# A change to a kernel

A Trainium2 kernel in raw Bass. Each change is traced through the code before it is run; then its result is given, and at the end why.

## The inputs

From the reference program:

~~~python
D_MODEL = 1024
BATCH = 1
SEQ = 1024
DEPTH = 1
GRID_W = 64
D_MIX = D_MODEL
D_ATTN = D_MIX // 2
D_FOUR = D_MIX - D_ATTN
N_HEADS_A = 8
HEAD_DIM = D_ATTN // N_HEADS_A
WIN_H = 8
WIN_W = 16
N_FOUR_GROUPS = 8
FOUR_GROUP_DIM = D_FOUR // N_FOUR_GROUPS
D_PROJ = 3 * D_ATTN + D_FOUR
N_EXPERT_GROUPS = 4
EXPERTS_PER_GROUP = 8
N_EXPERTS = N_EXPERT_GROUPS * EXPERTS_PER_GROUP
TOP_K_FINE = 2
D_EXPERT = D_MODEL // 4
RMS_EPS = 1e-6
kernel_name = "hymba_natten_fnet_hiermoe_encoder"
_drawn_inputs = setup_inputs
def setup_inputs(seed: int = 0) -> dict:
    key = jax.random.key(seed)
    ks = jax.random.split(key, 18)
    f32 = jnp.float32
    nrm = lambda k, shape, s: jax.random.normal(k, shape, f32) * s
    gain = lambda k, shape: 1.0 + 0.05 * jax.random.normal(k, shape, f32)
    return {
        "x": jax.random.normal(ks[0], (BATCH, SEQ, D_MODEL), f32),
        "norm_mix": gain(ks[1], (DEPTH, D_MODEL)),
        "w_in": nrm(ks[2], (DEPTH, D_MODEL, D_PROJ), D_MODEL ** -0.5),
        "rpb": nrm(ks[3], (DEPTH, N_HEADS_A, 2 * WIN_H - 1, 2 * WIN_W - 1), 0.5),
        "w_four": nrm(ks[4], (DEPTH, N_FOUR_GROUPS, FOUR_GROUP_DIM, FOUR_GROUP_DIM), FOUR_GROUP_DIM ** -0.5),
        "b_four": nrm(ks[5], (DEPTH, D_FOUR), 0.02),
        "g_attn_out": gain(ks[6], (DEPTH, D_ATTN)),
        "g_four_out": gain(ks[7], (DEPTH, D_FOUR)),
        "w_out": nrm(ks[8], (DEPTH, D_MIX, D_MODEL), D_MIX ** -0.5),
        "norm_moe": gain(ks[9], (DEPTH, D_MODEL)),
        "w_router_coarse": nrm(ks[10], (DEPTH, D_MODEL, N_EXPERT_GROUPS), D_MODEL ** -0.5),
        "b_router_coarse": nrm(ks[11], (DEPTH, N_EXPERT_GROUPS), 0.01),
        "w_router_fine": nrm(ks[12], (DEPTH, D_MODEL, N_EXPERTS), D_MODEL ** -0.5),
        "b_router_fine": nrm(ks[13], (DEPTH, N_EXPERTS), 0.01),
        "w_gate": nrm(ks[14], (DEPTH, N_EXPERTS, D_MODEL, D_EXPERT), D_MODEL ** -0.5),
        "w_up": nrm(ks[15], (DEPTH, N_EXPERTS, D_MODEL, D_EXPERT), D_MODEL ** -0.5),
        "w_down": nrm(ks[16], (DEPTH, N_EXPERTS, D_EXPERT, D_MODEL), D_EXPERT ** -0.5),
        "norm_final": gain(ks[17], (D_MODEL,)),
    }
def setup_inputs(seed=0):
    import zlib
    import numpy as np
    out = dict(_drawn_inputs(seed))
    spreads = {}
    factors = {'b_router_coarse': 13.188, 'b_router_fine': 4.128}
    for name, (base, spread) in spreads.items():
        noise = np.random.default_rng([zlib.crc32(name.encode()), seed]).standard_normal(out[name].shape)
        drawn = base * np.exp(spread * noise) if base else spread * noise
        out[name] = __import__('jax').numpy.asarray(drawn.astype(out[name].dtype))
    for name, factor in factors.items():
        out[name] = (out[name] * factor).astype(out[name].dtype)
    return out
~~~

## The kernel

This version passes the check below. Parts that the changes do not touch are left out, as marked.

~~~python
import concourse.bass as bass
import concourse.mybir as mybir
import numpy as np
from contextlib import ExitStack
P = 128
T, D = 1024, 1024
NT, KD = T // P, D // P
GRID_W, ROWS = 64, 16
HEADS, DH = 8, 64
WIN_H, WIN_W = 8, 16
DM = 512
NC = DM // P
# ... lines 13 to 19 left out
NG, NF = 4, 32
EPG = NF // NG
FE = 256
# ... lines 23 to 28 stand in the diff
RPB_PAD = 160
RPB_N = HEADS * RPB_R * RPB_C
Z0 = (RPB_R // 2 - 4) * RPB_C - 1
# ... lines 32 to 37 left out
def constants():
# ... lines 39 to 55 left out
    small[:, C_IOTA4:C_IOTA4 + NG] = np.arange(NG)
# ... lines 57 to 75 left out
def build(nc, io, out):
    f32, f32r, bf16 = mybir.dt.float32, mybir.dt.float32r, mybir.dt.bfloat16
    i32, u32 = mybir.dt.int32, mybir.dt.uint32
# ... lines 79 to 81 left out
    hn_dram = nc.dram_tensor("hn_rows", (T, D), f32).ap()
# ... lines 83 to 86 left out
    w_gate = io["w_gate"].rearrange("o e (k p) n -> p (o e) k n", p=P)
    w_up = io["w_up"].rearrange("o e (k p) n -> p (o e) k n", p=P)
    w_down = io["w_down"].rearrange("o e (k p) n -> p (o e) k n", p=P)
# ... lines 90 to 95 left out
    def at(name, kb, shape, dtype=f32):
        return nc.alloc_sbuf_tensor_at(name, shape, dtype, offset=BASE + int(kb * 32) * 32)
    def sem(name):
        return ctx.enter_context(nc.semaphore(name))
    with ctx:
# ... lines 101 to 110 left out
        xT_hi = at("xT_hi", 4, [P, KD, T], f32r)
        xT_lo = at("xT_lo", 36, [P, KD, T], f32r)
        x_in = at("x_in", 68, [P, NT, D])
        qT = at("qT", 68, [P, NC, T])
        kT = at("kT", 84, [P, NC, T])
        w_raw = at("w_raw", 100, [P, 2, KD, 256])
        w_hi = at("w_hi", 116, [P, 2, KD, 256], f32r)
        w_lo = at("w_lo", 132, [P, 2, KD, 256], f32r)
# ... lines 119 to 127 left out
        junk_x = at("junk_x", 165, [P, D])
# ... lines 129 to 151 left out
        wo_hi = [at("wo_hi0", 181, [P, KD, 512], f32r), at("wo_hi1", 4, [P, KD, 512], f32r)]
        wo_lo = [at("wo_lo0", 165, [P, KD, 512], f32r), at("wo_lo1", 20, [P, KD, 512], f32r)]
        mT_hi = at("mT_hi", 68, [P, KD, T], f32r)
        mT_lo = at("mT_lo", 100, [P, KD, T], f32r)
        h = at("h", 36, [P, NT, D])
        x_res = at("x_res", 132, [P, 4, 512])
        hn = at("hn", 140, [P, 2, D])
# ... lines 159 to 192 stand in the diff
        act_g = at("act_g", 148, [P, FE])
        hid = at("hid", 149, [P, FE])
        hidT_hi = at("hidT_hi", 150, [P, 2, P], f32r)
        hidT_lo = at("hidT_lo", 151, [P, 2, P], f32r)
# ... lines 197 to 203 stand in the diff
        idx_y = at("idx_y", 195.72, [P, 2, 1], u32)
        zero_i = at("zero_i", 195.75, [P, 1], u32)
# ... lines 206 to 216 stand in the diff
        w_loaded = [sem(f"w_loaded{i}") for i in range(2)]
        init_set, fill_set, rms_mid = (sem(n) for n in ("init_set", "fill_set", "rms_mid"))
        HALVES, ONES, WBD_ZERO, ZEROS, ODD_ZERO, TRI = 1, 2, 3, 4, 5, 7
        cols_tr, cols_set, m_done, m_set = (sem(n) for n in ("cols_tr", "cols_set", "m_done", "m_set"))
        x_sq, x_rs, x_scaled, x_tr, x_hi, x_lo = (sem(n) for n in ("x_sq", "x_rs", "x_scaled", "x_tr", "x_hi", "x_lo"))
        w_gained, w_hi_set, w_lo_set, proj_done, evac_act, evac_dve = (
            sem(n) for n in ("w_gained", "w_hi_set", "w_lo_set", "proj_done", "evac_act", "evac_dve"))
        v_stored = [sem(f"v_stored{i}") for i in range(4)]
        vk_in, rpb_mid, bias_in = (sem(n) for n in ("vk_in", "rpb_mid", "bias_in"))
        f1_done, f1_act, f1_dve, f2_done, f2_tmp, f2_dve, f_mid, f_mid_set, y_squared, y_summed, f_moved, f_rs = (
            sem(n) for n in ("f1_done", "f1_act", "f1_dve", "f2_done", "f2_tmp", "f2_dve", "f_mid", "f_mid_set", "y_squared", "y_summed", "f_moved", "f_rs"))
        bm_set, s_done, s_shift, p_set, p_tr, pT_act, pT_dve, pv_done = (
            sem(n) for n in ("bm_set", "s_done", "s_shift", "p_set", "p_tr", "pT_act", "pT_dve", "pv_done"))
        o_inv, o_normed, o_sq, o_rs, o_scaled, o_tr, oT_set = (
            sem(n) for n in ("o_inv", "o_normed", "o_sq", "o_rs", "o_scaled", "o_tr", "oT_set"))
        wo_loaded = [sem(f"wo_loaded{i}") for i in range(3)]
        wo_gained, wo_hi_set, wo_lo_set, m_hi_set, m_lo_set, wo_done, h_part, h_set = (
            sem(n) for n in ("wo_gained", "wo_hi_set", "wo_lo_set", "m_hi_set", "m_lo_set", "wo_done", "h_part", "h_set"))
        xr_loaded = [sem(f"xr_loaded{i}") for i in range(4)]
        gmoe_in, router_in, filled = (sem(n) for n in ("gmoe_in", "router_in", "filled"))
        h_sq, h_rs, hn_set, h_tr, hT_set, r_done = (sem(n) for n in ("h_sq", "h_rs", "hn_set", "h_tr", "hT_set", "r_done"))
        hn_stored = [sem(f"hn_stored{i}") for i in range(2)]
        rt, c_sub, c_exp, d_sub, d_exp, oh_set, rank_done, slots_set, vals_set, slots_scattered = (
            sem(n) for n in ("rt", "c_sub", "c_exp", "d_sub", "d_exp", "oh_set", "rank_done", "slots_set", "vals_set", "slots_scattered"))
        slots_loaded, xg_zero, most_set, gu_half, amid_done, amid_set = (
            sem(n) for n in ("slots_loaded", "xg_zero", "most_set", "gu_half", "amid_done", "amid_set"))
# ... lines 243 to 250 stand in the diff
        y_out = [sem(f"y_out{i}") for i in range(2)]
        xg_tr, xgT_hi_set, xgT_lo_set, gu_done, silu_set, hid_set, hid_tr, hidT_hi_set, hidT_lo_set, dn_done, y_set = (
            sem(n) for n in ("xg_tr", "xgT_hi_set", "xgT_lo_set", "gu_done", "silu_set", "hid_set", "hid_tr",
                             "hidT_hi_set", "hidT_lo_set", "dn_done", "y_set"))
        yp_loaded = x_loaded
        gfin_in, e_one, e_two, e_sq, e_rs, e_set = (sem(n) for n in ("gfin_in", "e_one", "e_two", "e_sq", "e_rs", "e_set"))
        out_stored = [sem(f"out_stored{i}") for i in range(4)]
# ... lines 258 to 261 left out
        for w, (kind, _) in enumerate(CHUNKS):
# ... lines 263 to 269 left out
        BY_ACT = [g for g, (_, kind, _, half) in enumerate(GROUPS) if kind in "qk" or (kind == "u" and half == 1)]
# ... lines 271 to 275 left out
        def wait_evacuated(eng, g):
            if g in BY_ACT:
                eng.wait_ge(evac_act, BY_ACT.index(g) + 1)
            else:
                eng.wait_ge(evac_dve, BY_DVE.index(g) + 1)
        QT = [(a, b) for a in range(2) for b in range(4)]
        M = len(QT) * HEADS
        def wait_pT(eng, m):
            eng.wait_ge(pT_dve if m % 2 else pT_act, m // 2 + 1)
# ... lines 285 to 289 left out
            return CHUNKS[w][1]
        def slot(p, k, d):
            return (p + d) % 2, k + (p + d) // 2
# ... lines 293 to 307 stand in the diff
            eng.wait_ge(most_set, 1)
            over = eng.value_load(most_i[0:1, 0:1])
            with eng.If(over > CAP):
                if before:
                    before()
                with eng.Fori(1, BLOCKS) as b:
                    expert_pass(eng, step, b)
            with eng.Else():
                eng.nop()
            eng.nop()
        @block.sync
        def _(sp):
            sp.dma_start(small[:], io["c_small"]).then_inc(consts_in, 16)
            sp.dma_start(slot_c[:], io["c_slots"]).then_inc(slotc_in, 16)
            for t in range(NT):
# ... lines 323 to 326 left out
                if t == 0:
                    for k, name in ((0, "norm_mix"), (8, "g_attn_out"), (12, "g_four_out"), (16, "b_four")):
                        src = io[name].rearrange("o (k p) -> (o k) p", p=P)
                        sp.dma_start(rows20[k:k + src.shape[0], :], src).then_inc(consts_in, 16)
            sp.wait_ge(init_set, WBD_ZERO)
            for g in range(FG):
                o = 64 * (g % 2)
                sp.dma_start(w_bd[o:o + 64, g // 2, o:o + 64], io["w_four"][0, g]).then_inc(wbd_in, 16)
            sp.dma_start(dft[:].rearrange("p a b c -> p (a b c)"), io["c_dft"]).then_inc(dft_in, 16)
            sp.dma_start(altrow[:], io["c_alt"]).then_inc(dft_in, 16)
            sp.wait_ge(init_set, ZEROS)
            rp = rpb_dram.ap()
            sp.dma_start(rp[:, RPB_PAD:RPB_PAD + RPB_N], io["rpb"].rearrange("o h a b -> o (h a b)")).then_inc(rpb_mid, 16)
# ... lines 340 to 355 left out
            for g in range(4):
                for j in range(4):
                    for lo_b, hi_b in ((0, 3), (1, 2)):
                        row = (4 * g + j) * GRID_W + COL_BASE[lo_b]
                        gap = COL_BASE[hi_b] - COL_BASE[lo_b]
                        src = bass.AP(v_dram.tensor, row * DM, [[DM, KC], [gap * DM, 2], [1, DM]])
# ... lines 362 to 364 left out
            for i in range(QR):
                src = bass.AP(rpb_dram, RPB_PAD + Z0 - RPB_C * i - (QC - 1), [[1, QC], [1, G_LEN]])
                sp.dma_start(bias_g[QC * i:QC * i + QC, :], src).then_inc(bias_in, 16)
            sp.dma_start(mask[:].rearrange("p a b -> p (a b)"), io["c_mask"]).then_inc(bias_in, 16)
            sp.wait_ge(f_rs, 1)
            def load_wo(i):
                n, c = i // KD, i % KD
# ... lines 372 to 379 left out
            for i in range(KD + 3):
# ... lines 381 to 383 left out
            for i in range(KD + 3, 2 * KD):
                load_xr(i - KD + 1)
                load_wo(i)
            sp.wait_ge(m_lo_set, NT)
            sp.dma_start(g_moe[:], io["norm_moe"].partition_broadcast(P).rearrange("p o n -> p (o n)")).then_inc(gmoe_in, 16)
            sp.dma_start(w_r[:, :, 0:NG], io["w_router_coarse"].rearrange("o (k p) n -> p (o k) n", p=P)).then_inc(router_in, 16)
            sp.dma_start(w_r[:, :, NG:], io["w_router_fine"].rearrange("o (k p) n -> p (o k) n", p=P)).then_inc(router_in, 16)
            sp.dma_start(b_r[:, 0:NG], io["b_router_coarse"].partition_broadcast(P).rearrange("p o n -> p (o n)")).then_inc(router_in, 16)
            sp.dma_start(b_r[:, NG:], io["b_router_fine"].partition_broadcast(P).rearrange("p o n -> p (o n)")).then_inc(router_in, 16)
# ... lines 393 to 395 left out
            for i in range(9, 2 * NT):
                load_xr(i)
                if i == 9:
                    sp.wait_ge(fill_set, 1)
                    sp.dma_start(slot_dram.rearrange("(p a) b -> p (a b)", p=P), fill[:]).then_inc(filled, 16)
                if i >= 12:
                    store_hn(i - 12)
# ... lines 403 to 441 stand in the diff
                sp.wait_ge(slots_scattered, 16 * 2 * NT)
                with sp.Fori(1, BLOCKS) as b:
                    sp.wait_ge(idxx_set, NF * b)
# ... lines 445 to 453 stand in the diff
                sp.wait_ge(y_out[0], 16 * NF // 2)
# ... lines 455 to 460 stand in the diff
            for i in range(4):
                sp.wait_ge(out_stored[i], 32)
            for i in range(2):
                sp.wait_ge(hn_stored[i], 64)
            sp.wait_ge(filled, 16)
        @block.scalar
        def _(act):
            def split_w_hi(w):
# ... lines 469 to 471 left out
                act.activation(w_hi[:, w % 2, :, :], w_raw[:, w % 2, :, :], ACT.Copy).then_inc(w_hi_set, 1)
# ... lines 473 to 481 left out
            for t in range(NT):
                if t + 2 < NT:
                    x_square(t + 2)
                for j in range(2):
                    act.wait_ge(x_tr, 2 * t + j + 1)
                    act.activation(xT_hi[:, 4 * j:4 * j + 4, t * P:(t + 1) * P], x_bank(t, j)[:, :].rearrange("p (k n) -> p k n", n=P),
                                   ACT.Copy).then_inc(x_hi, 1)
# ... lines 489 to 491 left out
            for g, (w, kind, s, half) in enumerate(GROUPS):
                if g in BY_ACT:
# ... lines 494 to 496 left out
                    if kind == "u":
                        if c >= 2:
                            wait_evacuated(act, u_group(c - 2, 0))
                        act.activation(u_top[:, c % 2, :], src, ACT.Copy).then_inc(evac_act, 1)
                    elif kind == "q":
                        dst = qT[:, c, 512 * half:512 * half + 512].rearrange("p (b i w) -> p i b w", b=4, i=QR)[:, :, :, ::-1]
                        act.activation(dst, src.rearrange("p (i b w) -> p i b w", i=QR, b=4), ACT.Copy, scale=-DH ** -0.5).then_inc(evac_act, 1)
                    else:
                        act.activation(kT[:, c, 512 * half:512 * half + 512], src, ACT.Copy).then_inc(evac_act, 1)
# ... lines 506 to 508 left out
                if g == 8:
                    act.wait_ge(m_done, 2)
                    for i in range(2):
                        act.activation(m_chan[:, i, :, :].rearrange("p c n -> p (c n)"), bank[6 + i][:, :], ACT.Copy).then_inc(m_set, 1)
            for i in range(4):
                act.wait_ge(f1_done, i + 1)
                act.activation(a_even[:, i, :], bank[4 + i][:, :], ACT.Copy).then_inc(f1_act, 1)
            act.wait_ge(amid_done, 1)
            act.activation(a_mid[:], bank[0][0:1, :], ACT.Copy).then_inc(amid_set, 1)
# ... lines 518 to 534 left out
            def o_scale(q):
                act.wait_ge(o_rs, q + 1)
                act.wait_ge(o_sq, q + 1)
                act.activation(o_sb[:, q % 2, :], o_sb[:, q % 2, :], ACT.Copy, scale=ss_o[:, q:q + 1]).then_inc(o_scaled, 1)
            def o_place(q):
# ... lines 540 to 542 left out
                act.activation(dst, bank[7][:, :].rearrange("p (c r w) -> p c r w", c=NC, w=QC)[:, :, :, ::-1], ACT.Copy).then_inc(oT_set, 1)
            def split_wo_hi(i):
                n, c = i // KD, i % KD
                act.wait_ge(wo_gained, i + 1)
                act.activation(wo_hi[n][:, c, :], wo_raw[:, i % 3, :], ACT.Copy).then_inc(wo_hi_set, 1)
            def pT_copy(m):
# ... lines 549 to 551 left out
                act.activation(pT[:, m % 2, :], bank[3 + m % 2][:, 0:NK], ACT.Copy).then_inc(pT_act, 1)
            for m in range(M):
# ... lines 554 to 572 left out
                if m >= 14 and m % 6 == 2 and (m - 14) // 6 < KD:
# ... lines 574 to 577 left out
            for t in range(NT):
                for j, src in ((0, oT), (1, yT)):
                    act.wait_ge(oT_set, 8)
                    act.activation(mT_hi[:, 4 * j:4 * j + 4, t * P:(t + 1) * P], src[:, :, t * P:(t + 1) * P], ACT.Copy).then_inc(m_hi_set, 1)
            for i in range(KD, 2 * KD):
                split_wo_hi(i)
            for t in range(NT + 1):
# ... lines 585 to 587 left out
                if t >= 1:
                    u = t - 1
                    act.wait_ge(h_tr, 2 * u + 1)
# ... lines 591 to 618 stand in the diff
                    act.wait_ge(gu_done, n)
# ... lines 620 to 638 stand in the diff
            act.activation(r8[:, 6, :], r8[:, 5, :], ACT.Exp).then_inc(d_exp, 1)
            all_blocks(act, step)
            for t in range(NT):
# ... lines 642 to 644 left out
                act.activation(junk_f[:], fin[:, t % 3, :], ACT.Square, accum_out=ss_e[:, t:t + 1]).then_inc(e_sq, 1)
        @block.vector
        def _(dve):
            def split_w_lo(w):
                dve.wait_ge(w_hi_set, w + 1)
                dve.tensor_tensor(w_lo[:, w % 2, :, :], w_raw[:, w % 2, :, :], w_hi[:, w % 2, :, :].bitcast(f32), ALU.subtract)\
# ... lines 651 to 661 left out
            for t in range(NT + 1):
# ... lines 663 to 667 left out
                if t:
                    u = t - 1
                    for j in range(2):
                        dve.wait_ge(x_hi, 2 * u + j + 1)
                        part = (slice(None), slice(4 * j, 4 * j + 4), slice(u * P, (u + 1) * P))
                        dve.tensor_tensor(xT_lo[part], x_bank(u, j)[:, :].rearrange("p (k n) -> p k n", n=P), xT_hi[part].bitcast(f32),
                                          ALU.subtract).then_inc(x_lo, 1)
            split_w_lo(1)
            for g, (w, kind, s, half) in enumerate(GROUPS):
                if g in BY_DVE:
                    dve.wait_ge(proj_done, g + 1)
                    src = bank[g % 4][:, :]
                    if kind == "u":
# ... lines 681 to 687 left out
                        dve.tensor_tensor(u_odd[:, c, 1:HALF], src[:, 1:HALF], rev, ALU.subtract).then_inc(evac_dve, 1)
# ... lines 689 to 734 left out
            def split_wo_lo(i):
                n, c = i // KD, i % KD
                dve.wait_ge(wo_hi_set, i + 1)
                dve.tensor_tensor(wo_lo[n][:, c, :], wo_raw[:, i % 3, :], wo_hi[n][:, c, :].bitcast(f32), ALU.subtract).then_inc(wo_lo_set, 1)
# ... lines 739 to 783 left out
            for t in range(NT + 1):
# ... lines 785 to 791 left out
                if t:
                    u = t - 1
                    dve.wait_ge(h_tr, 2 * u + 2)
                    if u >= 2:
                        dve.wait_ge(r_done, u - 1)
# ... lines 797 to 809 left out
            dve.wait_ge(r_done, NT)
# ... lines 811 to 813 left out
            link(dve.tensor_reduce(c_max, lg[:, :, 0:NG], AX.X, ALU.max))
            dve.tensor_tensor(c_d[:], lg[:, :, 0:NG], over_last(c_max, NG), ALU.subtract).then_inc(c_sub, 1)
            dve.wait_ge(c_sub, 1)
            link(dve.tensor_scalar(c_eq[:], c_d[:], 0.0, None, ALU.is_equal))
            link(dve.scalar_tensor_tensor(c_cand[:], c_eq[:], -100.0, over_tiles(small[:, C_IOTA4:C_IOTA4 + NG], NG), ALU.mult, ALU.add))
            link(dve.tensor_reduce(gi, c_cand[:], AX.X, ALU.min))
            link(dve.tensor_tensor(f_eq[:], over_tiles(grp, NF), over_last(gi, NF), ALU.is_equal))
            link(dve.tensor_scalar(f_eq[:], f_eq[:], -1.0, BIG, ALU.add, ALU.mult))
            link(dve.tensor_tensor(f_m[:], lg[:, :, NG:], f_eq[:], ALU.add))
# ... lines 823 to 832 left out
            dve.tensor_tensor(dm, m2, m1, ALU.subtract).then_inc(d_sub, 1)
            dve.wait_ge(rank_done, 1)
            ranks = bank[7][:, 0:NT * NF].rearrange("p (t n) -> p t n", n=NF)
            dve.tensor_tensor(pick[:, 0, :, :], ranks, oh1[:], ALU.mult)
            link(dve.tensor_tensor(pick[:, 1, :, :], ranks, oh2[:], ALU.mult))
            link(dve.tensor_reduce(r8[:, 10:12, :].rearrange("p c t -> p (c t)"), pick[:].rearrange("p c t n -> p (c t) n"), AX.X, ALU.add))
            dve.wait_ge(slotc_in, 16)
            for c in range(2):
                dve.tensor_tensor(in_slot[:, c, :, :], slot_c[:, S_SLOT:S_SLOT + P].unsqueeze(1).broadcast_to([P, NT, P]),
                                  over_last(r8[:, 10 + c, :], P), ALU.is_equal).then_inc(in_slot_set, 1)
            row, empty, y_row, wrap = (table[:, i, :] for i in range(4))
# ... lines 844 to 854 left out
            link(dve.tensor_reduce(gsum, c_e[:], AX.X, ALU.add))
# ... lines 856 to 860 left out
            def place_all():
                link(dve.tensor_copy(rank_i[:], ranks))
                link(dve.tensor_single_scalar(rank_i[:], rank_i[:], 7, ALU.arith_shift_right))
                link(dve.tensor_copy(rank_b[:], rank_i[:]))
                link(dve.scalar_tensor_tensor(rank[:], rank_b[:], float(NF * CAP - CAP), ranks, ALU.mult, ALU.add))
                link(dve.tensor_tensor(rank[:], rank[:], over_tiles(small[:, C_SLOT:C_SLOT + NF], NF), ALU.add))
                dve.tensor_tensor(pick[:, 0, :, :], rank[:], oh1[:], ALU.mult)
# ... lines 868 to 876 stand in the diff
                    dve.wait_ge(xgT_hi_set, 2 * n1 + j + 1)
                    dve.tensor_tensor(xgT_lo[:, 4 * j:4 * j + 4, :].rearrange("p k n -> p (k n)"), bank[2 + j][:, :],
                                      xgT_hi[:, 4 * j:4 * j + 4, :].rearrange("p k n -> p (k n)").bitcast(f32), ALU.subtract).then_inc(xgT_lo_set, 1)
            def y_rows_out(n2, p2, k2):
                dve.wait_ge(dn_done, n2 + 1)
# ... lines 882 to 892 stand in the diff
                    dve.wait_ge(silu_set, n)
                    ge(dve, hid_tr, n - 1)
                    dve.tensor_tensor(hid[:], act_g[:], bank[pp][:, FE:2 * FE], ALU.mult).then_inc(hid_set, 1)
                if l is None or l >= 2:
                    y_rows_out(n - 2, p, k - 1)
                if l != 0:
                    dve.wait_ge(hidT_hi_set, n)
# ... lines 900 to 914 stand in the diff
                        dve.wait_ge(e_set, t - 2)
                    dve.wait_ge(yp_loaded[t], 32)
                    dve.scalar_tensor_tensor(fin[:, t % 3, :], y_pair[:, t, 0, :], mix_w[:, 0, t:t + 1], h[:, t, :], ALU.mult, ALU.add).then_inc(e_one, 1)
                    dve.wait_ge(e_one, t + 1)
                    dve.scalar_tensor_tensor(fin[:, t % 3, :], y_pair[:, t, 1, :], mix_w[:, 1, t:t + 1], fin[:, t % 3, :], ALU.mult, ALU.add).then_inc(e_two, 1)
# ... lines 920 to 925 stand in the diff
        @block.gpsimd
        def _(pool):
            rms_count = [0]
# ... lines 929 to 935 left out
            def gain_w(w):
                pool.wait_ge(w_loaded[w % 2], 16 * (w // 2 + 1))
                pool.tensor_tensor(w_raw[:, w % 2, :, :], w_raw[:, w % 2, :, :], g_mix.unsqueeze(2).broadcast_to([P, KD, 256]), ALU.mult)\
# ... lines 939 to 946 left out
            for t in range(NT):
                rms(ss_x[:, t:t + 1], x_sq, t + 1, x_rs, D)
# ... lines 949 to 954 left out
            def gain_wo(i):
                n, c = i // KD, i % KD
# ... lines 957 to 959 left out
            for m in range(M):
# ... lines 961 to 965 left out
                view = bass.AP(bias_g, z, [[G_LEN, P], [RPB_C, KR], [1, KC]])
                pool.tensor_tensor(bm[:, m % 3, :].rearrange("p (r w) -> p r w", w=KC), mask[:, q, :].rearrange("p (r w) -> p r w", w=KC),
                                   view, ALU.subtract).then_inc(bm_set, 1)
# ... lines 969 to 972 left out
                if m >= 12 and m % 6 == 0 and (m - 12) // 6 < KD:
                    gain_wo((m - 12) // 6)
            rms(ss_o[:, 7:8], o_sq, 8, o_rs, DM)
            for i in range(KD, 2 * KD):
# ... lines 977 to 980 left out
            pool.iota(slot_val[:, :, :, 1], pattern=[[P, NT], [T, 2]], base=0, channel_multiplier=1).then_inc(vals_set, 1)
            for t in range(NT):
# ... lines 983 to 989 stand in the diff
            for c, one_hot in enumerate((oh1, oh2)):
                pool.tensor_scalar(sel[:, c, :, 0, :], one_hot[:], slot_c[:, S_ROW:S_ROW + 1], None, ALU.mult).then_inc(sel_set, 1)
                tiles = slot_c[:, S_TILE + c * NT:S_TILE + (c + 1) * NT].unsqueeze(2).broadcast_to([P, NT, NF])
                pool.tensor_tensor(sel[:, c, :, 1, :], one_hot[:], tiles, ALU.mult).then_inc(sel_set, 1)
            def scatter_slots():
                pool.wait_ge(filled, 16)
                pool.wait_ge(slots_set, 1)
                pool.wait_ge(vals_set, 3)
                for t in range(NT):
                    for c in range(2):
                        pool.indirect_dma_start(slot_dram, bass.IndirectOffsetOnAxis(ap=slot_of[:, c, t:t + 1], axis=0), slot_val[:, t, c, :], None)\
                            .then_inc(slots_scattered, 16)
            def gather(e2, n2, p2, k2):
# ... lines 1003 to 1005 left out
                pool.indirect_dma_start(xg[:, p2, :], None, hn_dram, bass.IndirectOffsetOnAxis(ap=idx_x[:, p2, :], axis=0),
                                        bounds_check=T - 1, oob_is_err=False).then_inc(xg_in[p2], 16)
            def scatter(e2, n2, p2, k2):
                pool.wait_ge(y_set, n2 + 1)
                ge(pool, y_out[p2], 16 * k2)
                pool.tensor_tensor(idx_y[:, p2, :], slot_all[:, e2, 1:2], zero_i[:], ALU.add).then_inc(idxy_set, 1)
                pool.wait_ge(idxy_set, n2 + 1)
# ... lines 1013 to 1019 stand in the diff
                        pool.wait_ge(vals_set, 1)
                    else:
                        pool.wait_ge(slots_loaded, n // NF * 16)
                    gather(e, n, p, k)
                    pn, kn = slot(p, k, 1)
                    gather(e + 1, n + 1, pn, kn)
                if l is None or l + 2 < NF:
                    pool.wait_ge(xg_tr, n + 1)
                    gather(e + 2, n + 2, p, k + 1)
                if l is None or l >= 2:
# ... lines 1030 to 1036 stand in the diff
            pool.wait_ge(xg_zero, 1)
            for i in range(2):
                pool.wait_ge(hn_stored[i], 64)
            all_blocks(pool, step, scatter_slots)
            for t in range(NT):
                rms(ss_e[:, t:t + 1], e_sq, t + 1, e_rs, D)
        @block.tensor
        def _(pe):
# ... lines 1045 to 1059 left out
            for g, (w, kind, s, half) in enumerate(GROUPS):
# ... lines 1061 to 1065 left out
                if g == 8:
                    pe.wait_ge(wbd_in, 16 * FG)
                    for i, c in enumerate((C_CC, C_SC)):
# ... lines 1069 to 1074 left out
                for k in range(KD):
                    first, last = k == 0, k == KD - 1
# ... lines 1077 to 1179 left out
            for i in range(2 * NT):
# ... lines 1181 to 1186 left out
                for part in range(2):
                    for k in range(4):
                        c = 4 * part + k
                        if t == 0:
                            pe.wait_ge(wo_lo_set, KD * n + c + 1)
# ... lines 1192 to 1205 left out
                def route(u):
# ... lines 1207 to 1209 left out
                    for k in range(KD):
                        last = pe.matmul(bank[6][:, u * (NG + NF):(u + 1) * (NG + NF)], hT[:, u % 2, k, :], w_r[:, k, :],
                                         start=(k == 0), stop=(k == KD - 1))
                    last.then_inc(r_done, 1)
# ... lines 1214 to 1228 left out
            for c in range(2):
                pe.wait_ge(in_slot_set, c + 1)
                for t in range(NT):
                    last = pe.matmul(bank[6][:, 0:2 * NF], in_slot[:, c, t, :], sel[:, c, t, :, :].rearrange("p a e -> p (a e)"),
                                     start=(c == 0 and t == 0), stop=(c == 1 and t == NT - 1))
            last.then_inc(table_done, 1)
            def x_T(n1, p1, k1):
                pe.wait_ge(xg_in[p1], 16 * (k1 + 1))
                ge(pe, xgT_lo_set, 2 * n1)
                for d in range(KD):
                    last = pe.transpose(bank[2 + d // 4][:, d % 4 * P:(d % 4 + 1) * P], xg[:, p1, d * P:(d + 1) * P], ident)
                last.then_inc(xg_tr, 1)
            def gate_up(n, p, j):
                pe.wait_ge(gu_lo_set, 2 * n + j + 1)
                for k in range(4):
# ... lines 1244 to 1250 stand in the diff
                if more:
                    pe.wait_ge(xgT_lo_set, 2 * n + 2)
                    ge(pe, hid_set, n - 1)
                    gate_up(n, p, 0)
                if l != 0:
                    pe.wait_ge(hid_set, n)
                    ge(pe, hidT_lo_set, n - 1)
                    for c in range(2):
                        last = pe.transpose(bank[4][:, c * P:(c + 1) * P], hid[:, c * P:(c + 1) * P], ident)
                    last.then_inc(hid_tr, 1)
                if more:
                    gate_up(n, p, 1)
                if l is None or l < NF - 1:
                    pn, kn = slot(p, k, 1)
                    x_T(n + 1, pn, kn)
                if l != 0:
                    pe.wait_ge(hidT_lo_set, n)
                    pe.wait_ge(dn_lo_set, n)
                    ge(pe, y_set, n - 1)
                    pp = (p + 1) % 2
                    for c in range(2):
                        for half in range(2):
                            cols_ = slice(512 * half, 512 * half + 512)
                            last = three(pe, bank[5 + half][:, :], hidT_hi[:, c, :], hidT_lo[:, c, :],
                                         dn_hi[:, pp, c, cols_], dn_lo[:, pp, c, cols_], c == 0, c == 1)
                    last.then_inc(dn_done, 1)
            all_blocks(pe, step)
_INPUTS = ("x", "norm_mix", "w_in", "rpb", "w_four", "b_four", "g_attn_out", "g_four_out", "w_out", "norm_moe",
           "w_router_coarse", "b_router_coarse", "w_router_fine", "b_router_fine", "w_gate", "w_up", "w_down", "norm_final")
def kernel(**inputs):
# ... lines 1281 to 1285 left out
    io = {name: nc.dram_tensor(name, a.shape, mybir.dt.float32, kind="ExternalInput").ap() for name, a in arrays.items()}
    out = nc.dram_tensor("out", (1, T, D), mybir.dt.float32, kind="ExternalOutput").ap()
    build(nc, io, out)
    result = run_bass_kernel_spmd(nc, [arrays], core_ids=[0])
    return result.results[0]["out"]
~~~

## The check

Each version is built for the chip and then run in the instruction-level simulator with its race detector on. The run must end, and the outputs must be finite and agree with the reference within bounds. A version can fail by a data race, a semaphore race, a deadlock, NaN or inf, wrong values, a read of memory that it has not written, or a refusal by the build. The simulator fills memory that was never written with NaN and refuses most reads of bytes that still belong to an earlier tile. The race detector takes semaphore waits and drains, with what follows from them, as order. Queue order serves between TensorE's matmuls and transposes, except in the row-tile case below; on another engine it does not order a compute instruction's write after an earlier compute instruction's read, whatever the distance. It also counts as data races, when nothing orders them, two engines on one PSUM bank and 32-partition quadrant, reads included; two matmuls from different row tiles of one tiling mode into one bank and quadrant; and two Pool instructions in which different Q7 cores both read or both write the same 16 partitions, the cores being counted from each operand's start partition. A wait on an engine's compute instruction covers its earlier compute instructions. Most reads of SBUF or PSUM bytes last written under another tensor's name are refused, padding included.

## Change 1, to the kernel above

~~~diff
--- before.py
+++ after.py
@@ -23,6 +23,8 @@
 CAP = P
 BLOCKS = T // CAP
 SLOTS = BLOCKS * NF * CAP
+RING = 3
+USES = [(NF - r + RING - 1) // RING for r in range(RING)]
 SKIP = 1 << 20
 EPS = 1e-6
 BIG = 1e30
@@ -159,34 +161,34 @@
         junk_h = at("junk_h", 148, [P, D])
         g_moe = at("g_moe", 152, [P, D])
         w_r = at("w_r", 156, [P, KD, NG + NF])
-        b_r = at("b_r", 157.2, [P, NG + NF])
+        b_r = at("b_r", 186.55, [P, NG + NF])
         fill = at("fill", 158, [P, 512], u32)
         hT = at("hT", 165, [P, 2, KD, P])
-        lg = at("lg", 173, [P, NT, NG + NF])
-        c_d = at("c_d", 174.2, [P, NT, NG])
-        c_e = at("c_e", 174.4, [P, NT, NG])
-        c_eq = at("c_eq", 174.6, [P, NT, NG])
-        c_cand = at("c_cand", 174.8, [P, NT, NG])
-        r8 = at("r8", 175, [P, 12, NT])
+        lg = at("lg", 191, [P, NT, NG + NF])
+        c_d = at("c_d", 192.2, [P, NT, NG])
+        c_e = at("c_e", 192.4, [P, NT, NG])
+        c_eq = at("c_eq", 192.6, [P, NT, NG])
+        c_cand = at("c_cand", 192.8, [P, NT, NG])
+        r8 = at("r8", 193, [P, 12, NT])
         f_m = at("f_m", 176, [P, NT, NF])
         f_eq = at("f_eq", 177, [P, NT, NF])
         f_cand = at("f_cand", 178, [P, NT, NF])
         oh1 = at("oh1", 197, [P, NT, NF])
         oh2 = at("oh2", 198, [P, NT, NF])
         oh = at("oh", 181, [P, NT, NF], bf16)
-        rank = at("rank", 182, [P, NT, NF])
-        rank_i = at("rank_i", 183, [P, NT, NF], i32)
-        rank_b = at("rank_b", 184, [P, NT, NF])
-        pick = at("pick", 185, [P, 2, NT, NF])
-        sel = at("sel", 160, [P, 2, NT, 2, NF], bf16)
+        rank = at("rank", 150, [P, NT, NF])
+        rank_i = at("rank_i", 196, [P, NT, NF], i32)
+        rank_b = at("rank_b", 151, [P, NT, NF])
+        pick = at("pick", 148, [P, 2, NT, NF])
+        sel = at("sel", 184, [P, 2, NT, 2, NF], bf16)
         in_slot = at("in_slot", 187, [P, 2, NT, P], bf16)
-        table = at("table", 162, [P, 4, NF])
-        gu_raw = at("gu_raw", 68, [P, 2, KD, 2, FE])
-        dn_raw = at("dn_raw", 100, [P, 2, 2, D])
+        table = at("table", 186, [P, 4, NF])
+        gu_raw = [at(f"gu_raw{i}", kb, [P, KD, 2, FE]) for i, kb in enumerate((68, 84, 152))]
+        dn_raw = [at(f"dn_raw{i}", kb, [P, 2, D]) for i, kb in enumerate((100, 108, 199))]
         gu_hi = at("gu_hi", 4, [P, KD, 2 * FE], f32r)
         gu_lo = at("gu_lo", 20, [P, KD, 2 * FE], f32r)
         dn_hi = at("dn_hi", 116, [P, 2, 2, D], f32r)
-        dn_lo = at("dn_lo", 165, [P, 2, 2, D], f32r)
+        dn_lo = at("dn_lo", 168, [P, 2, 2, D], f32r)
         xg = at("xg", 132, [P, 2, D])
         xgT_hi = at("xgT_hi", 140, [P, KD, P], f32r)
         xgT_lo = at("xgT_lo", 144, [P, KD, P], f32r)
@@ -197,7 +199,7 @@
         y_sb = at("y_sb", 187, [P, 2, D])
         slot_all = at("slot_all", 195, [P, NF, 2], u32)
         slot_val = at("slot_val", 195.3, [P, NT, 2, 2], u32)
-        slot_f = at("slot_f", 199, [P, 2, NT])
+        slot_f = at("slot_f", 186.75, [P, 2, NT])
         slot_of = at("slot_of", 195.5, [P, 2, NT], u32)
         mix_w = at("mix_w", 195.6, [P, 2, NT])
         idx_x = at("idx_x", 195.7, [P, 2, 1], u32)
@@ -206,11 +208,11 @@
         most = at("most", 195.8, [P, 2], f32)
         most_i = at("most_i", 195.9, [P, 2], i32)
         y_pair = at("y_pair", 68, [P, NT, 2, D])
-        g_fin = at("g_fin", 152, [P, D])
+        g_fin = at("g_fin", 132, [P, D])
         fin = at("fin", 4, [P, 3, D])
         o_fin = at("o_fin", 16, [P, 4, D])
         junk_f = at("junk_f", 32, [P, D])
-        ss_e = at("ss_e", 156, [P, 8])
+        ss_e = at("ss_e", 136, [P, 8])
         bank = [ctx.enter_context(nc.psum_tensor(f"bank{i}", [P, 512], f32)) for i in range(8)]
         consts_in, wbd_in, dft_in = (sem(n) for n in ("consts_in", "wbd_in", "dft_in"))
         x_loaded = [sem(f"x_loaded{t}") for t in range(NT)]
@@ -243,8 +245,8 @@
         f_ssum, hT_set_act = (sem(n) for n in ("f_ssum", "hT_set_act"))
         slotc_in, sel_set, in_slot_set, table_done, table_set = (
             sem(n) for n in ("slotc_in", "sel_set", "in_slot_set", "table_done", "table_set"))
-        gu_loaded = [sem(f"gu_loaded{i}") for i in range(2)]
-        dn_loaded = [sem(f"dn_loaded{i}") for i in range(2)]
+        gu_loaded = [sem(f"gu_loaded{i}") for i in range(RING)]
+        dn_loaded = [sem(f"dn_loaded{i}") for i in range(RING)]
         gu_hi_set, gu_lo_set, dn_hi_set, dn_lo_set = (sem(n) for n in ("gu_hi_set", "gu_lo_set", "dn_hi_set", "dn_lo_set"))
         idxx_set, idxy_set, idx_seen = sem("idxx_set"), sem("idxy_set"), sem("idx_seen")
         xg_in = [sem(f"xg_in{i}") for i in range(2)]
@@ -293,15 +295,20 @@
         def ge(eng, which, value):
             if not isinstance(value, int) or value > 0:
                 eng.wait_ge(which, value)
+        def ring_at(l, b):
+            return l % RING, USES[l % RING] * b + l // RING
         def expert_pass(eng, step, b):
             def peeled(l):
-                step(l, l, NF * b + l, NF // 2 * b + l // 2, l % 2)
+                step(l, l, NF * b + l, NF // 2 * b + l // 2, l % 2, lambda d: ring_at(l + d, b))
             for l in range(4):
                 peeled(l)
-            with eng.Fori(2, NF // 2 - 1) as i:
-                for p in range(2):
-                    step(None, 2 * i + p, NF * b + 2 * i + p, NF // 2 * b + i, p)
-            for l in (NF - 2, NF - 1, NF):
+            with eng.Fori(0, 4) as i:
+                for u in range(6):
+                    def ring(d):
+                        place, uses = ring_at(4 + u + d, b)
+                        return place, uses + 2 * i
+                    step(None, 6 * i + 4 + u, NF * b + 6 * i + 4 + u, NF // 2 * b + 3 * i + (4 + u) // 2, u % 2, ring)
+            for l in range(28, NF + 1):
                 peeled(l)
         def all_blocks(eng, step, before=None):
             expert_pass(eng, step, 0)
@@ -403,39 +410,30 @@
             for t in range(4, NT):
                 store_hn(t)
             sp.wait_ge(wo_done, 4 * NT)
-            def load_gu(n, e, p, reuse):
-                if reuse:
-                    sp.wait_ge(gu_hi_set, 2 * (n - 1))
-                    sp.wait_ge(gu_lo_set, 2 * (n - 1))
-                sp.dma_start(gu_raw[:, p, :, 0, :], w_gate[:, e, :, :]).then_inc(gu_loaded[p], 16)
-                sp.dma_start(gu_raw[:, p, :, 1, :], w_up[:, e, :, :]).then_inc(gu_loaded[p], 16)
-            def load_dn(n, e, p, reuse):
-                if reuse:
-                    sp.wait_ge(dn_hi_set, n - 1)
-                    sp.wait_ge(dn_lo_set, n - 1)
-                sp.dma_start(dn_raw[:, p, :, :], w_down[:, e, :, :]).then_inc(dn_loaded[p], 16)
-            def one(e):
-                return bass.ds(e, 1)
-            def load_expert(n, e, p, reuse):
-                if isinstance(e, int):
-                    load_gu(n, e, p, reuse)
-                    load_dn(n, e, p, reuse)
-                    return
-                if reuse:
-                    sp.wait_ge(gu_hi_set, 2 * (n - 1))
-                    sp.wait_ge(gu_lo_set, 2 * (n - 1))
-                sp.dma_start(gu_raw[:, p, :, 0, :], w_gate[:, one(e), :, :].rearrange("p o k n -> p (o k) n")).then_inc(gu_loaded[p], 16)
-                sp.dma_start(gu_raw[:, p, :, 1, :], w_up[:, one(e), :, :].rearrange("p o k n -> p (o k) n")).then_inc(gu_loaded[p], 16)
-                if reuse:
-                    sp.wait_ge(dn_hi_set, n - 1)
-                    sp.wait_ge(dn_lo_set, n - 1)
-                sp.dma_start(dn_raw[:, p, :, :], w_down[:, one(e), :, :].rearrange("p o k n -> p (o k) n")).then_inc(dn_loaded[p], 16)
-            load_expert(0, 0, 0, False)
-            load_expert(1, 1, 1, False)
-            sp.dma_start(g_fin[:], io["norm_final"].rearrange("(o n) -> o n", o=1).partition_broadcast(P).rearrange("p o n -> p (o n)")).then_inc(gfin_in, 16)
-            with sp.Fori(1, NF // 2) as i:
-                for p in range(2):
-                    load_expert(2 * i + p, 2 * i + p, p, True)
+            def one(ap, e):
+                return ap[:, bass.ds(e, 1), :, :].rearrange("p o k n -> p (o k) n")
+            def load_expert(e, r, split):
+                if split is not None:
+                    sp.wait_ge(gu_hi_set, 2 * split)
+                    sp.wait_ge(gu_lo_set, 2 * split)
+                sp.dma_start(gu_raw[r][:, :, 0, :], one(w_gate, e)).then_inc(gu_loaded[r], 16)
+                sp.dma_start(gu_raw[r][:, :, 1, :], one(w_up, e)).then_inc(gu_loaded[r], 16)
+                if split is not None:
+                    sp.wait_ge(dn_hi_set, split)
+                    sp.wait_ge(dn_lo_set, split)
+                sp.dma_start(dn_raw[r][:], one(w_down, e)).then_inc(dn_loaded[r], 16)
+            def load_rest(b):
+                with sp.Fori(1, NF // RING) as i:
+                    for r in range(RING):
+                        load_expert(RING * i + r, r, NF * b + RING * i + r - RING + 1)
+                for l in range(NF // RING * RING, NF):
+                    load_expert(l, l % RING, NF * b + l - RING + 1)
+            load_expert(0, 0, None)
+            load_expert(1, 1, None)
+            sp.wait_ge(r_done, NT)
+            sp.wait_ge(filled, 16)
+            load_expert(2, 2, None)
+            load_rest(0)
             sp.wait_ge(most_set, 1)
             over = sp.value_load(most_i[0:1, 0:1])
             with sp.If(over > CAP):
@@ -445,9 +443,9 @@
                     sp.wait_ge(idxy_set, NF * b)
                     sp.dma_start(slot_all[:], slot_dram[bass.ds(b * NF * CAP, NF * CAP), :].rearrange("(e s) b -> s e b", s=CAP))\
                       .then_inc(slots_loaded, 16)
-                    with sp.Fori(0, NF // 2) as i:
-                        for p in range(2):
-                            load_expert(NF * b + 2 * i + p, 2 * i + p, p, True)
+                    for r in range(RING):
+                        load_expert(r, r, NF * b)
+                    load_rest(b)
                 sp.wait_ge(y_out[0], 16 * NF // 2 * BLOCKS)
                 sp.wait_ge(y_out[1], 16 * NF // 2 * BLOCKS)
             with sp.Else():
@@ -455,6 +453,8 @@
                 sp.wait_ge(y_out[1], 16 * NF // 2)
             for t in range(NT):
                 sp.dma_start(y_pair[:, t, :, :], y_rows[:, t, :, :]).then_inc(yp_loaded[t], 16)
+                if t == 1:
+                    sp.dma_start(g_fin[:], io["norm_final"].rearrange("(o n) -> o n", o=1).partition_broadcast(P).rearrange("p o n -> p (o n)")).then_inc(gfin_in, 16)
             for t in range(NT):
                 sp.wait_ge(e_set, t + 1)
                 sp.dma_start(out_rows[:, t, :], o_fin[:, t % 4, :]).then_inc(out_stored[t % 4], 16)
@@ -591,28 +591,28 @@
                     if u >= 2:
                         act.wait_ge(r_done, u - 1)
                     act.activation(hT[:, u % 2, 0:4, :].rearrange("p k n -> p (k n)"), bank[4][:, :], ACT.Copy).then_inc(hT_set_act, 1)
-            def gu_hi_half(n1, p1, k1, j):
-                act.activation(gu_hi[:, 4 * j:4 * j + 4, :], gu_raw[:, p1, 4 * j:4 * j + 4, :, :].rearrange("p k a n -> p k (a n)"),
+            def gu_hi_half(r, j):
+                act.activation(gu_hi[:, 4 * j:4 * j + 4, :], gu_raw[r][:, 4 * j:4 * j + 4, :, :].rearrange("p k a n -> p k (a n)"),
                                ACT.Copy).then_inc(gu_hi_set, 1)
-            def dn_high(n1, p1, k1):
-                act.wait_ge(dn_loaded[p1], 16 * (k1 + 1))
+            def dn_high(n1, p1, r, uses):
+                act.wait_ge(dn_loaded[r], 16 * (uses + 1))
                 ge(act, dn_done, n1 - 1)
-                act.activation(dn_hi[:, p1, :, :], dn_raw[:, p1, :, :], ACT.Copy).then_inc(dn_hi_set, 1)
-            def first_splits(n1, p1, k1):
-                act.wait_ge(gu_loaded[p1], 32 * (k1 + 1))
+                act.activation(dn_hi[:, p1, :, :], dn_raw[r][:], ACT.Copy).then_inc(dn_hi_set, 1)
+            def first_splits(n1, r, uses):
+                act.wait_ge(gu_loaded[r], 32 * (uses + 1))
                 ge(act, gu_done, n1)
-                gu_hi_half(n1, p1, k1, 0)
-                gu_hi_half(n1, p1, k1, 1)
-                dn_high(n1, p1, k1)
+                gu_hi_half(r, 0)
+                gu_hi_half(r, 1)
+                dn_high(n1, 0, r, uses)
             def xgT_high(n1):
                 act.wait_ge(xg_tr, n1 + 1)
                 act.wait_ge(gu_done, n1) if not isinstance(n1, int) or n1 > 0 else None
                 act.activation(xgT_hi[:, 0:4, :].rearrange("p k n -> p (k n)"), bank[2][:, :], ACT.Copy).then_inc(xgT_hi_set, 1)
                 act.activation(xgT_hi[:, 4:8, :].rearrange("p k n -> p (k n)"), bank[3][:, :], ACT.Copy).then_inc(xgT_hi_set, 1)
-            def step(l, e, n, k, p):
+            def step(l, e, n, k, p, ring):
                 if l == 0:
                     if not isinstance(n, int):
-                        first_splits(n, p, k)
+                        first_splits(n, *ring(0))
                     xgT_high(n)
                 if l != 0:
                     pp, kp = slot(p, k, -1)
@@ -620,19 +620,19 @@
                     ge(act, hid_set, n - 1)
                     act.activation(act_g[:], bank[pp][:, 0:FE], ACT.Silu).then_inc(silu_set, 1)
                 if l != 0 and (l is None or l < NF):
-                    dn_high(n, p, k)
+                    dn_high(n, p, *ring(0))
                 if l != 0:
                     act.wait_ge(hid_tr, n)
                     act.activation(hidT_hi[:].rearrange("p k n -> p (k n)"), bank[4][:, 0:2 * P], ACT.Copy).then_inc(hidT_hi_set, 1)
                 if l is None or l < NF - 1:
-                    pn, kn = slot(p, k, 1)
-                    act.wait_ge(gu_loaded[pn], 32 * (kn + 1))
+                    r, uses = ring(1)
+                    act.wait_ge(gu_loaded[r], 32 * (uses + 1))
                     act.wait_ge(gu_half, n + 1)
-                    gu_hi_half(n + 1, pn, kn, 0)
+                    gu_hi_half(r, 0)
                     xgT_high(n + 1)
-                    gu_hi_half(n + 1, pn, kn, 1)
+                    gu_hi_half(r, 1)
             act.wait_ge(wo_done, 4 * NT)
-            first_splits(0, 0, 0)
+            first_splits(0, *ring_at(0, 0))
             act.wait_ge(c_sub, 1)
             act.activation(c_e[:], c_d[:], ACT.Exp).then_inc(c_exp, 1)
             act.wait_ge(d_sub, 1)
@@ -868,9 +868,9 @@
                 link(dve.tensor_tensor(pick[:, 1, :, :], rank[:], oh2[:], ALU.mult))
                 link(dve.tensor_reduce(slot_f[:].rearrange("p c t -> p (c t)"), pick[:].rearrange("p c t n -> p (c t) n"), AX.X, ALU.add))
                 dve.tensor_copy(slot_of[:], slot_f[:]).then_inc(slots_set, 1)
-            def gu_lo_half(p1, j, n1):
+            def gu_lo_half(r, j, n1):
                 dve.wait_ge(gu_hi_set, 2 * n1 + j + 1)
-                dve.tensor_tensor(gu_lo[:, 4 * j:4 * j + 4, :], gu_raw[:, p1, 4 * j:4 * j + 4, :, :].rearrange("p k a n -> p k (a n)"),
+                dve.tensor_tensor(gu_lo[:, 4 * j:4 * j + 4, :], gu_raw[r][:, 4 * j:4 * j + 4, :, :].rearrange("p k a n -> p k (a n)"),
                                   gu_hi[:, 4 * j:4 * j + 4, :].bitcast(f32), ALU.subtract).then_inc(gu_lo_set, 1)
             def xgT_low(n1):
                 for j in range(2):
@@ -882,11 +882,11 @@
                 ge(dve, y_out[p2], 16 * k2)
                 dve.tensor_copy(y_sb[:, p2, 0:512], bank[5][:, :])
                 dve.tensor_copy(y_sb[:, p2, 512:], bank[6][:, :]).then_inc(y_set, 1)
-            def step(l, e, n, k, p):
+            def step(l, e, n, k, p, ring):
                 if l == 0:
                     if not isinstance(n, int):
-                        gu_lo_half(p, 0, n)
-                        gu_lo_half(p, 1, n)
+                        gu_lo_half(ring(0)[0], 0, n)
+                        gu_lo_half(ring(0)[0], 1, n)
                     xgT_low(n)
                 if l != 0:
                     pp, kp = slot(p, k, -1)
@@ -900,15 +900,14 @@
                     dve.tensor_tensor(hidT_lo[:].rearrange("p k n -> p (k n)"), bank[4][:, 0:2 * P],
                                       hidT_hi[:].rearrange("p k n -> p (k n)").bitcast(f32), ALU.subtract).then_inc(hidT_lo_set, 1)
                 if l is None or l < NF - 1:
-                    gu_lo_half(slot(p, k, 1)[0], 0, n + 1)
+                    gu_lo_half(ring(1)[0], 0, n + 1)
                 if l is None or l < NF - 1:
                     xgT_low(n + 1)
-                    gu_lo_half(slot(p, k, 1)[0], 1, n + 1)
+                    gu_lo_half(ring(1)[0], 1, n + 1)
                 if l == NF:
                     pp, kp = slot(p, k, -1)
                     y_rows_out(n - 1, pp, kp)
             all_blocks(dve, step, place_all)
-            dve.wait_ge(gfin_in, 16)
             for t in range(NT + 2):
                 if t < NT:
                     if t >= 3:
@@ -920,6 +919,8 @@
                 if t >= 2:
                     u = t - 2
                     dve.wait_ge(e_rs, u + 1)
+                    if u == 0:
+                        dve.wait_ge(gfin_in, 16)
                     if u >= 4:
                         dve.wait_ge(out_stored[u % 4], 16 * (u // 4))
                     dve.scalar_tensor_tensor(o_fin[:, u % 4, :], fin[:, u % 3, :], ss_e[:, u:u + 1], g_fin[:], ALU.mult, ALU.mult).then_inc(e_set, 1)
@@ -983,7 +984,7 @@
                 rms(ss_h[:, t:t + 1], h_sq, t + 1, h_rs, D)
             for j in range(2):
                 pool.wait_ge(gu_hi_set, j + 1)
-                pool.tensor_tensor(gu_lo[:, 4 * j:4 * j + 4, :], gu_raw[:, 0, 4 * j:4 * j + 4, :, :].rearrange("p k a n -> p k (a n)"),
+                pool.tensor_tensor(gu_lo[:, 4 * j:4 * j + 4, :], gu_raw[0][:, 4 * j:4 * j + 4, :, :].rearrange("p k a n -> p k (a n)"),
                                    gu_hi[:, 4 * j:4 * j + 4, :].bitcast(f32), ALU.subtract).then_inc(gu_lo_set, 1)
             pool.wait_ge(slotc_in, 16)
             pool.wait_ge(oh_set, 1)
@@ -1013,7 +1014,7 @@
                 pool.sem_inc(idx_seen, 1)
                 pool.indirect_dma_start(y_dram, bass.IndirectOffsetOnAxis(ap=idx_y[:, p2, :], axis=0), y_sb[:, p2, :], None,
                                         bounds_check=2 * T - 1, oob_is_err=False).then_inc(y_out[p2], 16)
-            def step(l, e, n, k, p):
+            def step(l, e, n, k, p, ring):
                 if l == 0:
                     if isinstance(n, int):
                         pool.wait_ge(table_set, 2)
@@ -1030,7 +1031,7 @@
                     scatter(e - 2, n - 2, p, k - 1)
                 if l is None or l < NF:
                     pool.wait_ge(dn_hi_set, n + 1)
-                    pool.tensor_tensor(dn_lo[:, p, :, :], dn_raw[:, p, :, :], dn_hi[:, p, :, :].bitcast(f32), ALU.subtract).then_inc(dn_lo_set, 1)
+                    pool.tensor_tensor(dn_lo[:, p, :, :], dn_raw[ring(0)[0]][:], dn_hi[:, p, :, :].bitcast(f32), ALU.subtract).then_inc(dn_lo_set, 1)
                 if l == NF:
                     pp, kp = slot(p, k, -1)
                     scatter(e - 1, n - 1, pp, kp)
@@ -1244,7 +1245,7 @@
                     d = 4 * j + k
                     last = three(pe, bank[p][:, :], xgT_hi[:, d, :], xgT_lo[:, d, :], gu_hi[:, d, :], gu_lo[:, d, :], d == 0, d == KD - 1)
                 last.then_inc(gu_done if j else gu_half, 1)
-            def step(l, e, n, k, p):
+            def step(l, e, n, k, p, ring):
                 if l == 0:
                     x_T(n, p, k)
                 more = l is None or l < NF
~~~

### Trace

1. The diff, hunk by hunk:
   - `RING = 3`, `USES`: three weight slots, use counts [11, 11, 10].
   - Allocations: `b_r` 157.2→186.55; `lg`, `c_*`, `r8` to 191–193.4; `rank`, `rank_b`, `pick` to 148–152; `rank_i` to 196; `sel` to 184, `table` to 186; `gu_raw` is three 16 KiB buffers (68, 84, 152); `dn_raw` three of 8 KiB (100, 108, 199); `dn_lo` 165→168.
   - `slot_f` to 186.75; `g_fin` to 132, `ss_e` to 136.
   - `gu_loaded`, `dn_loaded`: three semaphores each.
   - `ring_at` and `expert_pass`: four peeled steps, four trips of six, peeled 28 to 32.
   - SP: new `load_expert`, `load_rest`; slot 2 waits for `r_done` and `filled`; `g_fin` load moved after `y_pair` tile 1.
   - ACT, DVE, Pool and PE steps take `ring`; the DVE `gfin_in` wait moves to `u == 0`.

2. Ring arithmetic. Does `ring` agree with the loads? Peeled l = 0..3 give slots 0, 1, 2, 0 with uses 0, 0, 0, 1. In the loop, i = 0, u = 0, d = 0 is l = 4: slot 1, use 1. At i = 3, u = 5, l = 27: `ring_at(9)` is slot 0, use 3, plus 6 makes 9, which is 27 // 3. With d = 1 it is `ring_at(10)`, slot 1, use 9 for l = 28. Peeled l = 31 is slot 1, use 10. In block b the base is `USES[r] * b`, and slots 0, 1, 2 receive 11, 11, 10 loads a pass. The counts agree.

3. Slot reuse. Expert l waits for `2 * (l - 2)` on both gu split semaphores and `l - 2` on both dn ones. For l = 3 that is 2 and 1, so expert 0 is fully split. For l = 17 it is 30 and 15, so expert 14, slot 2's last user, is done. For l = 31 it is 58 and 29, covering expert 28 in slot 1. In a later block the first three loads wait for all `NF * b` splits. `load_rest(b)` adds `NF * b` consistently. The loader is ordered behind its readers.

4. Bytes of slot 2. `gu_raw[2]` spans 152 to 168, over `g_moe`, `w_r`, `fill` and the first 3 KiB of `hT`. `sp.wait_ge(r_done, NT)` covers PE's reads of `hT` and `w_r`, and what led to them; `sp.wait_ge(filled, 16)` covers the store from `fill`. `dn_lo` now starts at 168, so it no longer touches slot 2. `dn_raw[2]` ends at 207 KiB above `BASE`; `BASE` is in a left-out line, so that total cannot be formed.

5. The block 184 to 197 needs more care, because `wo_hi0` is `at("wo_hi0", 181, [P, KD, 512], f32r)`: 8 × 512 × 4 = 16,384 bytes, or 181 to 197. Its last use is the n = 0 half of the output projection. `sel`, `in_slot`, `lg` and the router scratch come after routing: the DVE has waited for `r_done` = 8 and Pool for `oh_set`, which need every h tile.

6. `b_r` is different: a DMA fills it early. The printed order on SP is `sp.wait_ge(m_lo_set, NT)`, then `g_moe`, two loads of `w_r`, and `sp.dma_start(b_r[:, 0:NG], ...)` and `b_r[:, NG:]`. At its old place, 157.2, it lay clear of `wo_hi0`. Now it takes 144 bytes from 186.55 to about 186.69. Chunk c = 2 of `wo_hi0` spans 185 to 187, so the load lands on columns near 396 to 432 of that chunk, in all 128 partitions.

7. Has PE finished with that chunk when `m_lo_set` reaches 8? `split_wo_hi(i)` writes `wo_hi[n][:, c, :]` for c = 0..7 at n = 0. PE's loop is `for i in range(2 * NT)`, and for each i it goes over `c = 4 * part + k`, so c = 2 is used for every tile of the half. The operand it pairs with is mT. `m_lo_set` is raised by the split that produces mT_lo, so it is a producer of PE's input, not a report that PE is done. The last tile's projection can only follow its mT_lo.

8. Could an earlier wait on SP cover it? `load_xr(i - KD + 1)` for i = 11..15 goes up to `load_xr(8)`. Its body is left out, but `x_res` has four slots, so reuse by number 8 calls for the consumption of number 4. That would leave projections 5, 6 and 7 outstanding, and with n = 0 first these still read `wo_hi0`. `load_wo(15)` depends on the splits that free `wo_raw`. The explicit full wait, `sp.wait_ge(wo_done, 4 * NT)`, stands well after the `b_r` loads. Had the loop interleaved the halves, `wo_hi0` would be in use even later.

9. What follows: PE's earlier reads of `wo_hi0` chunk 2 and the DMA write of `b_r` have no semaphore between them for the last tiles. The SBUF page of the Trainium skill says DMA and engine ports are separate, so nothing physical orders them either. The write can also precede the tile 7 read, which would then find bytes of `b_r`; that read would be refused or wrong, but the unordered pair is there in either case.

10. Remaining places. `g_fin` and `ss_e` take `xg`'s bytes after the final `y_out` waits, which imply all transposes of `xg` are done. The DVE now waits for `gfin_in` before its first use of `g_fin`. `pick` at 148 is used before the first Silu into `act_g`: the table matmul comes after `in_slot_set`, which the DVE raises after the reduce of `pick`. In `place_all`, `pick` and `rank` are rewritten before they are read. `y_sb` overlies `lg` and `r8`, but the DVE writes it in step 2, after routing.

11. Weighing: the ring itself holds together. The `b_r` load into live `wo_hi0` bytes occurs in the projection phase, before any expert code, and does not depend on the data. A refused read is the other face of the same fault, but the unordered write against PE's reads of tiles near 5 should be met first. The forecast is a data race on SBUF around 186.55 KiB between SP's `b_r` DMA and the output projection matmuls.

Verdict before the run: it fails with a data race (chance of passing: 6 in 100).

### Result

The version failed with a data race.

~~~text
RaceCondition: Single-core race (core 0)
WRITE(b_r_110) without proper synchronization with prior op READ(wo_hi0_98) which is PE instruction #1782, but this WRITE is only synchronized with PE instructions through #1751. The current op is SDMA packets on HWDGE queue of SP (qSPDynamicHW) engines 0,1,2,3,4,5,6,7,8,9,10,11,12,13,14,15 (#120 on engine 0).
Prior Instruction I-6913 :  PE Matmult out=[dt.float32@bank2_set:[[512, 128], [1, 512]]] in=[dt.float32r@wo_hi0_98_set+1024:[[4096, 128], [1, 512]], dt.float32r@mT_hi_102_set+2944:[[8192, 128], [1, 128]]] start_tensor_calc=False stop_tensor_calc=False tile_size=(128, 128) tile_position=(0, 0) 
Current Instruction I-339 :  SP DMACopy out=[dt.float32@b_r_110_set:[[36, 128], [1, 4]]] in=[dt.float32@b_router_coarse_set:[[0, 128], [1, 4]]] queue=qSPDynamicHW mode=Copy oob_is_err=True cce_op=AluOpType.bypass single_packet=False ant_dge_precooked=True  update:S[router_in]+=16
~~~

## Trying a fix

Steps 6 to 9 found this. In the message, `wo_hi0` at offset 1024 is chunk 2, `mT_hi` at 2944 is tile 7's columns, and `#1782` stands beyond the `#1751` that the write is synchronized through. `b_r` needs bytes outside `wo_hi0`; at 157.2, `gu_raw[2]` must additionally wait for the DVE's bias addition.

~~~diff
--- before.py
+++ after.py
@@ -162,5 +162,5 @@
         g_moe = at("g_moe", 152, [P, D])
         w_r = at("w_r", 156, [P, KD, NG + NF])
-        b_r = at("b_r", 186.55, [P, NG + NF])
+        b_r = at("b_r", 157.2, [P, NG + NF])
         fill = at("fill", 158, [P, 512], u32)
         hT = at("hT", 165, [P, 2, KD, P])
@@ -432,4 +432,5 @@
             load_expert(1, 1, None)
             sp.wait_ge(r_done, NT)
+            sp.wait_ge(c_sub, 1)
             sp.wait_ge(filled, 16)
             load_expert(2, 2, None)
~~~

At 157.2 `b_r` again follows `w_r` and precedes `fill`, clear of `wo_hi0`. `c_sub` is raised by the DVE after `lg` is complete, so its reads of `b_r` precede the slot 2 load. Nothing before `c_sub` needs expert 2, so no deadlock should arise, and no space is added. The remaining risk is another fault in the moved scratch or the three-slot ring that the early race hid; the printed orders there look sound. Chance of passing: 84 in 100.

The patched version passed the check.

The run confirms that `b_r` at 157.2 passes with the `c_sub` wait; the patched version was not run on a chip. It cures the fault and keeps the three-slot ring, but the load of expert 2 now also waits for the DVE's `c_sub`. That `b_r` is last read before `c_sub` rests on left-out lines, likely 811 to 813. The added wait was not tested alone.

## Why change 1 failed

The rule, from the check's text, is that a DMA's write needs a path of semaphore waits or drains from an engine's earlier reads of the same bytes, and readiness of the reader's input gives none. Before the change `b_r` at 157.2 shared no bytes with `wo_hi0`, so its early load needed no such path from the projection's reads of `wo_hi0`. A chip could be harmed too: the SBUF page of the Trainium skill gives DMA and engines separate ports, so an early load could replace weights of the last tiles' projection.

The trace in hindsight. The forecast was right. Step 6 decided it by setting `b_r` against `wo_hi0`, and step 7 by reading `m_lo_set` as a producer's count. Step 6 is false in "columns near 396 to 432": with the rounding in `at` they are 392 to 427, ending near 186.67 and not "about 186.69". Step 11 is false in "PE's reads of tiles near 5": the message names tile 7. Step 8's "projections 5, 6 and 7 outstanding" rested on the left-out body of `load_xr`; at 24 matmuls a tile, #1751 would likely end tile 5, leaving 6 and 7. Step 7 rested on the left-out `m_lo_set` increment. The result settles that no earlier SP wait covered tile 7.

To carry over. When a buffer filled by an early DMA is moved to a new address, list every tensor that shares those bytes. Check that the waits before that DMA follow from the completion of the earlier reads and writes there, not merely from the readiness of their inputs, and that whatever fills the bytes later waits for the moved buffer's readers.
